# Reordering the start of the first FFN: second token tile's squares, its mean-square step and the unit-4 split on ScalarE and VectorE

A Trainium2 kernel in raw Bass, reviewed for correctness before it was run.

## The reference

~~~python
import jax, jax.numpy as jnp
from jax import lax
import numpy as np
D_MODEL = 1024
BATCH = 1
SEQ = 256
DEPTH = 2
CHUNK = 64
Q_BLOCK = 128
D_FF = 2816
C_CONV = 512
CONV_WIDTH = 31
N_HEADS = 8
NOPE_DIM = 64
ROPE_DIM = 32
QK_DIM = NOPE_DIM + ROPE_DIM
V_DIM = 64
Q_LORA = 256
KV_LORA = 256
ROPE_THETA = 10000.0
EPS = 1e-6
D_IN = 2 * C_CONV + Q_LORA + KV_LORA + ROPE_DIM + 2 * D_MODEL
kernel_name = 'hybrid_conformer_mla_gated'
def _rms_norm(x, g):
    x32 = x.astype(jnp.float32)
    y = x32 * lax.rsqrt(jnp.mean(x32 * x32, axis=-1, keepdims=True) + EPS)
    return (y * g.astype(jnp.float32)).astype(x.dtype)
def _layer_norm(x, g, b):
    x32 = x.astype(jnp.float32)
    mu = jnp.mean(x32, axis=-1, keepdims=True)
    xc = x32 - mu
    y = xc * lax.rsqrt(jnp.mean(xc * xc, axis=-1, keepdims=True) + EPS)
    return (y * g.astype(jnp.float32) + b.astype(jnp.float32)).astype(x.dtype)
def _swiglu(h, w_gate, w_up, w_down):
    return (jax.nn.silu(h @ w_gate) * (h @ w_up)) @ w_down
def _rope(x, cos, sin):
    x1, x2 = jnp.split(x.astype(jnp.float32), 2, axis=-1)
    return jnp.concatenate([x1 * cos - x2 * sin, x2 * cos + x1 * sin], axis=-1).astype(x.dtype)
def _conv_module(u2, conv_w, conv_b, ln_g, ln_b, w_conv_out):
    a, gate = jnp.split(u2, 2, axis=-1)
    u = a * jax.nn.sigmoid(gate)
    u = lax.conv_general_dilated(
        u, conv_w[:, None, :], window_strides=(1,), padding=[(CONV_WIDTH - 1, 0)],
        dimension_numbers=('NWC', 'WIO', 'NWC'), feature_group_count=C_CONV) + conv_b
    u = jax.nn.silu(_layer_norm(u, ln_g, ln_b))
    return u @ w_conv_out
def _chunk_causal_attention(q, k, v):
    b, s, h, dq = q.shape
    nb = s // Q_BLOCK
    scale = dq ** -0.5
    key_chunk = jnp.arange(s) // CHUNK
    q_blocks = q.reshape(b, nb, Q_BLOCK, h, dq).transpose(1, 0, 2, 3, 4)
    def one_block(args):
        qi, i = args
        scores = jnp.einsum('bqhd,bkhd->bhqk', qi, k).astype(jnp.float32) * scale
        q_chunk = (i * Q_BLOCK + jnp.arange(Q_BLOCK)) // CHUNK
        mask = key_chunk[None, :] <= q_chunk[:, None]
        p = jax.nn.softmax(jnp.where(mask, scores, -jnp.inf), axis=-1)
        return jnp.einsum('bhqk,bkhd->bqhd', p.astype(v.dtype), v)
    out = lax.map(one_block, (q_blocks, jnp.arange(nb)))
    return out.transpose(1, 0, 2, 3, 4).reshape(b, s, h, v.shape[-1])
def _mla(c_q, c_kv, k_rope, cos, sin, cq_norm, ckv_norm, w_uq, w_ukv, q_norm, k_norm, w_mla_out):
    b, s, _ = c_q.shape
    q = (_rms_norm(c_q, cq_norm) @ w_uq).reshape(b, s, N_HEADS, QK_DIM)
    kv = (_rms_norm(c_kv, ckv_norm) @ w_ukv).reshape(b, s, N_HEADS, NOPE_DIM + V_DIM)
    k_nope, v = kv[..., :NOPE_DIM], kv[..., NOPE_DIM:]
    k_r = jnp.broadcast_to(k_rope[:, :, None, :], (b, s, N_HEADS, ROPE_DIM))
    k = jnp.concatenate([k_nope, k_r], axis=-1)
    q = _rms_norm(q, q_norm)
    k = _rms_norm(k, k_norm)
    q = jnp.concatenate([q[..., :NOPE_DIM], _rope(q[..., NOPE_DIM:], cos, sin)], axis=-1)
    k = jnp.concatenate([k[..., :NOPE_DIM], _rope(k[..., NOPE_DIM:], cos, sin)], axis=-1)
    o = _chunk_causal_attention(q, k, v)
    return o.reshape(b, s, N_HEADS * V_DIM) @ w_mla_out
def setup_inputs(seed: int = 0) -> dict:
    key = jax.random.key(seed)
    ks = jax.random.split(key, 32)
    def nrm(k, shape, fan_in):
        return jax.random.normal(k, shape, jnp.float32) * fan_in ** -0.5
    def gain(k, shape):
        return 1.0 + 0.05 * jax.random.normal(k, shape, jnp.float32)
    def small(k, shape, s):
        return s * jax.random.normal(k, shape, jnp.float32)
    x = jax.random.normal(ks[0], (BATCH, SEQ, D_MODEL), jnp.float32)
    offset = jax.random.randint(ks[1], (BATCH, 1), 0, 1024, dtype=jnp.int32)
    positions = offset + jnp.arange(SEQ, dtype=jnp.int32)[None, :]
    return {
        'x': x,
        'positions': positions,
        'ffn1_norm': gain(ks[2], (DEPTH, D_MODEL)),
        'ffn1_w_gate': nrm(ks[3], (DEPTH, D_MODEL, D_FF), D_MODEL),
        'ffn1_w_up': nrm(ks[4], (DEPTH, D_MODEL, D_FF), D_MODEL),
        'ffn1_w_down': nrm(ks[5], (DEPTH, D_FF, D_MODEL), D_FF),
        'mix_norm': gain(ks[6], (DEPTH, D_MODEL)),
        'w_in': nrm(ks[7], (DEPTH, D_MODEL, D_IN), D_MODEL),
        'gate_bias': small(ks[8], (DEPTH, 2, D_MODEL), 0.1),
        'conv_w': nrm(ks[9], (DEPTH, CONV_WIDTH, C_CONV), CONV_WIDTH),
        'conv_b': small(ks[10], (DEPTH, C_CONV), 0.02),
        'conv_ln_g': gain(ks[11], (DEPTH, C_CONV)),
        'conv_ln_b': small(ks[12], (DEPTH, C_CONV), 0.02),
        'w_conv_out': nrm(ks[13], (DEPTH, C_CONV, D_MODEL), C_CONV),
        'cq_norm': gain(ks[14], (DEPTH, Q_LORA)),
        'ckv_norm': gain(ks[15], (DEPTH, KV_LORA)),
        'w_uq': nrm(ks[16], (DEPTH, Q_LORA, N_HEADS * QK_DIM), Q_LORA),
        'w_ukv': nrm(ks[17], (DEPTH, KV_LORA, N_HEADS * (NOPE_DIM + V_DIM)), KV_LORA),
        'q_norm': gain(ks[18], (DEPTH, QK_DIM)),
        'k_norm': gain(ks[19], (DEPTH, QK_DIM)),
        'w_mla_out': nrm(ks[20], (DEPTH, N_HEADS * V_DIM, D_MODEL), N_HEADS * V_DIM),
        'w_out': nrm(ks[21], (DEPTH, D_MODEL, D_MODEL), D_MODEL),
        'ffn2_norm': gain(ks[22], (DEPTH, D_MODEL)),
        'ffn2_w_gate': nrm(ks[23], (DEPTH, D_MODEL, D_FF), D_MODEL),
        'ffn2_w_up': nrm(ks[24], (DEPTH, D_MODEL, D_FF), D_MODEL),
        'ffn2_w_down': nrm(ks[25], (DEPTH, D_FF, D_MODEL), D_FF),
    }
def reference(x, positions, ffn1_norm, ffn1_w_gate, ffn1_w_up, ffn1_w_down, mix_norm, w_in,
              gate_bias, conv_w, conv_b, conv_ln_g, conv_ln_b, w_conv_out, cq_norm, ckv_norm,
              w_uq, w_ukv, q_norm, k_norm, w_mla_out, w_out, ffn2_norm, ffn2_w_gate, ffn2_w_up,
              ffn2_w_down):
    b, s, _ = x.shape
    inv_freq = ROPE_THETA ** (-jnp.arange(0, ROPE_DIM, 2, dtype=jnp.float32) / ROPE_DIM)
    ang = positions.astype(jnp.float32)[..., None] * inv_freq
    cos = jnp.cos(ang)[:, :, None, :]
    sin = jnp.sin(ang)[:, :, None, :]
    o1 = 2 * C_CONV
    o2 = o1 + Q_LORA
    o3 = o2 + KV_LORA
    o4 = o3 + ROPE_DIM
    for l in range(DEPTH):
        x = x + 0.5 * _swiglu(_rms_norm(x, ffn1_norm[l]), ffn1_w_gate[l], ffn1_w_up[l], ffn1_w_down[l])
        h = _rms_norm(x, mix_norm[l])
        proj = h @ w_in[l]
        y_conv = _conv_module(proj[..., :o1], conv_w[l], conv_b[l], conv_ln_g[l], conv_ln_b[l],
                              w_conv_out[l])
        y_mla = _mla(proj[..., o1:o2], proj[..., o2:o3], proj[..., o3:o4], cos, sin,
                     cq_norm[l], ckv_norm[l], w_uq[l], w_ukv[l], q_norm[l], k_norm[l], w_mla_out[l])
        gates = jax.nn.sigmoid(proj[..., o4:].reshape(b, s, 2, D_MODEL) + gate_bias[l])
        y = gates[:, :, 0] * y_conv + gates[:, :, 1] * y_mla
        x = x + y @ w_out[l]
        x = x + 0.5 * _swiglu(_rms_norm(x, ffn2_norm[l]), ffn2_w_gate[l], ffn2_w_up[l], ffn2_w_down[l])
    return x
_drawn_inputs = setup_inputs
def setup_inputs(seed=0):
    import zlib
    import numpy as np
    out = dict(_drawn_inputs(seed))
    spreads = {}
    factors = {'gate_bias': 3.198,
     'conv_b': 2.993,
     'conv_ln_b': 6.404,
     'cq_norm': 8.0,
     'ckv_norm': 7.192,
     'q_norm': 8.0,
     'k_norm': 8.0}
    for name, (base, spread) in spreads.items():
        noise = np.random.default_rng([zlib.crc32(name.encode()), seed]).standard_normal(out[name].shape)
        drawn = base * np.exp(spread * noise) if base else spread * noise
        out[name] = __import__('jax').numpy.asarray(drawn.astype(out[name].dtype))
    for name, factor in factors.items():
        out[name] = (out[name] * factor).astype(out[name].dtype)
    return out
~~~

## The kernel before

This version passed the check below.

Parts that the change does not touch are left out, as marked.

~~~python
from contextlib import ExitStack
import numpy as np
import concourse.bass as bass
from concourse import mybir
ALU = mybir.AluOpType
ACT = mybir.ActivationFunctionType
AX = mybir.AxisListType
F32 = mybir.dt.float32
F32R = mybir.dt.float32r
BF16 = mybir.dt.bfloat16
I32 = mybir.dt.int32
U16 = mybir.dt.uint16
P = 128
DEPTH = 2
D = 1024
SEQ = 256
TT = SEQ // P
KD = D // P
F = 2816
FC = 256
NCH = F // FC
C = 512
CT = C // P
W = 31
H = 8
NOPE, ROPE, VD = 64, 32, 64
QK = NOPE + ROPE
HALF = ROPE // 2
QL = KVL = 256
PR = QL + KVL + ROPE
O1 = 2 * C
O4 = O1 + PR
CHUNK = 64
EPS = 1e-6
SCALE = float(QK) ** -0.5
MASKED = -1e30
UNIT = 4 * PR
RAW = 3
RING = 6
LEAD = 5
U_FFN = 3 * NCH
U_MIX = 24
U_LAYER = 2 * U_FFN + U_MIX
UB = (0, U_FFN + U_MIX)
UM = U_FFN
assert U_LAYER % RING == 0 and U_LAYER % RAW == 0
M_PR, M_C01, M_UQ, M_UKV, M_C23, M_G, M_MLA, M_CO, M_WO = 0, 2, 4, 5, 6, 8, 16, 18, 20
USED = [2048] * U_LAYER
USED[UM + M_PR] = USED[UM + M_PR + 1] = 4 * PR
USED[UM + M_UQ] = 2 * H * QK
EARLY_TAPS = (10, 8, 8)
POOL_FIRST, POOL_LAST = UM + 10, UM + 20
POOL_LATE = UM + 21
N_TAP = CT * (W + 1)
N_ROPE = 36
N_ROT = 15
V_W = 0
V_CB = CT * W
V_LG = V_CB + CT
V_LB = V_LG + CT
V_CQ = V_LB + CT
V_CKV = V_CQ + 2
V_QK = V_CKV + 2
V_N = V_QK + 2
# ... lines 65 to 78 left out
def trunk(nc, a):
    with ExitStack() as ctx:
        def sb(name, shape, dt=F32):
            return ctx.enter_context(nc.sbuf_tensor(name, shape, dt))
        def sem(name):
            return ctx.enter_context(nc.semaphore(name))
# ... lines 85 to 142 left out
        bank = ctx.enter_context(nc.psum_tensor("bank", [P, 8, 512], F32))
# ... lines 144 to 385 left out
        def _(pool):
# ... lines 387 to 398 left out
            for l in range(DEPTH):
# ... lines 400 to 481 left out
                nc.gpsimd.tensor_tensor(neg_qscale, rsqk[:, 0:16], neg_scale.to_broadcast([P, 16]),
                                        ALU.mult).then_inc(qscale_ready, 1)
                def split(u):
                    n = USED[u]
                    pool.wait_ge(whi_ready, l * U_LAYER + u + 1)
# ... lines 487 to 490 left out
                for u in range(POOL_FIRST, POOL_LAST + 1):
                    split(u)
                pool.wait_ge(lnv_ready, l + 1)
                root(rs, ms).then_inc(lnr_ready, 1)
                split(POOL_LATE)
                norm(l, 2)
        @block.tensor
# ... lines 498 to 885 left out
                ffn(l, 0)
                mixer(l)
                ffn(l, 1)
        @block.scalar
        def _(act):
            def split(l, u0, turns=0):
                n = (l * (U_LAYER // RAW) + turns + (u0 // RAW + 1)) * 32
                act.wait_ge(raw_landed[slot(u0, RAW)], n)
                act.wait_ge(unit_free, l * U_LAYER + turns * RAW + (u0 + 1))
                nc.scalar.activation(whi[:, slot(u0, RING), 0:USED[u0]], raw[:, slot(u0, RAW), 0:USED[u0]],
                                     ACT.Copy).then_inc(whi_ready, 1)
            def norm_squares(l, n, t):
                act.wait_ge(x_new, l * 6 + (n * TT + t + 1))
                if l == 0 and n == 0:
                    act.wait_ge(x_second, 16)
                    act.wait_ge(x_landed[1], 16)
                nc.scalar.activation(htok[:, t * D:(t + 1) * D], x[:, t, :], ACT.Square,
                                     accum_out=ss[:, t:t + 1]).then_inc(sq_ready, 1)
            def first_split(u, q):
                if q == 0:
                    act.wait_ge(first_landed[u], 32)
                else:
                    act.wait_ge(raw_landed[slot(u, RAW)], (u // RAW + 1) * 32)
                act.wait_ge(unit_free, u + 1)
                cols = slice(q * 1024, (q + 1) * 1024)
                nc.scalar.activation(whi[:, slot(u, RING), cols], raw[:, slot(u, RAW), cols],
                                     ACT.Copy).then_inc(whi_ready if q else first_hi, 1)
            def gained_round(l, n, t, h):
                act.wait_ge(ntr, per_norm_half(l, n, t, h))
                act.wait_ge(fgain_ready, n // 2 + 1)
                for k in range(4 * h, 4 * h + 4):
                    ins = nc.scalar.activation(hThi[:, k, t * P:(t + 1) * P],
                                               bank[:, norm_bank(l, n, t, h), (k - 4 * h) * P:(k - 4 * h + 1) * P],
                                               ACT.Copy,
                                               scale=fgain[:, n // 2, l, k:k + 1])
                ins.then_inc(nhi, 1)
            def load_factors(f):
                act.dma_start(gain_rows[f], norms[2 * f].rearrange("l (k p) -> (l k) p", p=P)).then_inc(fgain_landed[f], 16)
            def factors(f):
                act.wait_ge(fgain_turned, f + 1)
                nc.scalar.activation(fgain[:, f, :, :].rearrange("p l k -> p (l k)"), bank[:, f, 0:DEPTH * KD],
                                     ACT.Copy).then_inc(fgain_ready, 1)
            def ffn_rounds(l, n, t):
                for h in range(2):
                    gained_round(l, n, t, h)
            def ffn_norm(l, n, t):
                ffn_rounds(l, n, t)
                norm_squares(l, n, t)
            def norm_round(l, n, t):
                for h in range(2):
                    act.wait_ge(ntr, per_norm_half(l, n, t, h))
                    nc.scalar.activation(hThi[:, 4 * h:4 * h + 4, t * P:(t + 1) * P],
                                         bank[:, 6 + h, :].rearrange("p (k n) -> p k n", k=4),
                                         ACT.Copy).then_inc(nhi, 1)
            def ffn(l, f):
                def silu(c, t):
                    if t == 0:
                        act.wait_ge(gu_done, l * (2 * NCH) + c + (NCH * f + 1))
                    else:
                        unit_released(act, l, unit_gu(f, c, 1))
                    if isinstance(c, int) and c == 0:
                        act.wait_ge(rs_ready, per_norm(l, 2 * f, t))
                    nc.scalar.activation(sgate[:, t, :], gu_bank(c, t)[:, 0:FC], ACT.Silu,
                                         scale=rs[:, t:t + 1]).then_inc(silu_ready, 1)
                def split_planes(c, t):
                    act.wait_ge(gu_ready, per_ffn(l, f, c, t))
                    if t == 0 and not (isinstance(c, int) and (l, f, c) == (0, 0, 0)):
                        act.wait_ge(turned_landed, (per_turn(l, f, c) - 1) * 16)
                    words = gu[:, t, :].bitcast(U16).rearrange("p (k f b) -> p b k f", k=2, b=2)
                    nc.scalar.activation(planes[:, :, :, t, :], words, ACT.Copy).then_inc(planes_ready, 1)
                def round_joined(c, c0):
                    act.wait_ge(joined, per_turn(l, f, c) + 1)
                    if not (isinstance(c, int) and c < 2):
                        unit_released(act, l, c * 3 + UB[f])
                    nc.scalar.activation(gThi[:, (c0 % 2) * 2:(c0 % 2) * 2 + 2, :], g_turned.rearrange("p (k n) -> p k n", k=2),
                                         ACT.Copy).then_inc(ghi, 2)
                def round_gu(c, c0, t):
                    act.wait_ge(gtr, (l * 2 + f) * TT + t + 1)
                    nc.scalar.activation(gThi[:, (c0 % 2) * 2:(c0 % 2) * 2 + 2, t * P:(t + 1) * P],
                                         bank[:, 6 + t, 0:2 * P].rearrange("p (k n) -> p k n", k=2),
                                         ACT.Copy).then_inc(ghi, 1)
                def first():
                    if (l, f) == (0, 0):
                        for q in range(2):
                            first_split(2, q)
                        silu(0, 0)
                        for q in range(2):
                            first_split(3, q)
                        norm_squares(0, 0, 1)
                        silu(0, 1)
                        factors(1)
                        split_planes(0, 0)
                        split(0, 4)
                        split_planes(0, 1)
                        return
                    split(l, UB[f] + 2)
                    silu(0, 0)
                    norm_squares(l, 2 * f, 1)
                    split(l, UB[f] + 3)
                    split_planes(0, 0)
                    silu(0, 1)
                    split(l, UB[f] + 4)
                    split_planes(0, 1)
                def pair(c, c0, i=0):
                    u = UB[f] + 2 + 3 * c0
                    split(l, u, i)
                    silu(c, 0)
                    split(l, u + 1, i)
                    round_joined(c - 1, c0 - 1)
                    split_planes(c, 0)
                    silu(c, 1)
                    split(l, u + 2, i)
                    split_planes(c, 1)
                first()
                pair(1, 1)
                with act.Fori(0, (NCH - 3) // 2) as i:
                    pair(i * 2 + 2, 2, i * 2)
                    pair(i * 2 + 3, 3, i * 2)
                c = NCH - 1
                final = (l, f) == (DEPTH - 1, 1)
                after = (l, UB[f] + U_FFN) if f == 0 else (l + 1, 0)
                split(l, UB[f] + U_FFN - 1)
                silu(c, 0)
                round_joined(c - 1, c - 1)
                round_gu(c, c, 0)
                if not final:
                    split(*after)
                if f == 0:
                    norm_squares(l, 1, 0)
                silu(c, 1)
                if not final:
                    split(after[0], after[1] + 1)
                round_gu(c, c, 1)
            def mixer(l):
                s = iter(range(UM + LEAD, UM + U_MIX + LEAD))
                def one():
                    split(l, next(s))
                def load_bias(g):
                    act.dma_start(bias[:, :], a["gate_bias"][l, g // 2:g // 2 + 1, (g % 2) * C:(g % 2 + 1) * C]
                                  .to_broadcast([P, C])).then_inc(bias_landed, 16)
                load_bias(0)
                act.wait_ge(rope_step, (l + 1) * N_ROPE)
                for i in range(2):
                    nc.scalar.activation(cossin[:, 1 - i, :, :], ang[:, i, :, :], ACT.Sin).then_inc(trig_ready, 1)
                for t in range(TT):
                    if t == 0:
                        act.wait_ge(pr_done, l + 1)
                    else:
                        unit_released(act, l, UM + M_PR + 1)
                    nc.scalar.activation(krope[:, t, :], bank[:, 2 * t + 1, PR // 2 - ROPE:PR // 2], ACT.Copy)
                    nc.scalar.activation(pr[:, t, :].rearrange("p (m n) -> p m n", m=2),
                                         bank[:, 2 * t:2 * t + 2, 0:PR // 2], ACT.Copy).then_inc(pr_ready, 1)
                    act.wait_ge(pr_ready, l * 2 + t + 1)
                    for j in range(2):
                        nc.scalar.activation(junk[:, t, j * QL:(j + 1) * QL], pr[:, t, j * QL:(j + 1) * QL], ACT.Square,
                                             accum_out=ss4[:, 2 * t + j:2 * t + j + 1]).then_inc(pr_sq, 1)
                one()
                one()
                act.wait_ge(vec_landed, (l + 1) * 48)
                for j in range(2):
                    act.wait_ge(lat_tr, l * 2 + j + 1)
                    for k in range(2):
                        nc.scalar.activation(gThi[:, 2 * j + k, :], bank[:, 6 + j, k * SEQ:(k + 1) * SEQ], ACT.Copy,
                                             scale=vec[:, V_CQ + 2 * j + k:V_CQ + 2 * j + k + 1]).then_inc(lat_hi, 1)
                one()
                unit_released(act, l, UM + M_C01 + 1)
                nc.scalar.activation(cacc[:, 0:2, :].rearrange("p c n -> p (c n)"), bank[:, 5, :], ACT.Tanh,
                                     scale=0.5).then_inc(tanh_ready, 1)
                one()
                for t in range(TT):
                    for b, c0, c1 in q_pieces(t):
                        if t == 0 and c0 == 0:
                            act.wait_ge(q_done, l + 1)
                        else:
                            unit_released(act, l, UM + M_UQ)
                        nc.scalar.activation(qtok[:, t, :, :].rearrange("p h d -> p (h d)")[:, c0:c1], b,
                                             ACT.Copy).then_inc(q_ready, 1)
                act.wait_ge(q_ready, (l + 1) * 4)
# ... lines 1064 to 1166 left out
            for l in range(DEPTH):
# ... lines 1168 to 1177 left out
                norm_round(l, 1, 0)
                norm_squares(l, 1, 1)
                norm_round(l, 1, 1)
                for u in range(UM + 2, UM + LEAD):
                    split(l, u)
                mixer(l)
                ffn_norm(l, 2, 0)
# ... lines 1185 to 1187 left out
        def _(dve):
            def split(l, u0, turns=0):
                dve.wait_ge(whi_ready, l * U_LAYER + turns * RAW + (u0 + 1))
                n = USED[u0]
# ... lines 1192 to 1194 left out
            def rest(out, in_, hi):
                return nc.vector.tensor_tensor(out, in_, hi.bitcast(F32), ALU.subtract)
            def norm_scale(l, n, t):
                dve.wait_ge(sq_ready, per_norm(l, n, t))
                nc.vector.tensor_scalar(ms[:, t:t + 1], ss[:, t:t + 1], 1.0 / D, EPS, ALU.mult,
                                        ALU.add).then_inc(ms_ready, 1)
            def norm_apply(l, n, t):
                dve.wait_ge(rs_ready, per_norm(l, n, t))
                if t == 0:
                    dve.wait_ge(gain_landed, l * 16 + 16)
                nc.vector.scalar_tensor_tensor(out=htok[:, t * D:(t + 1) * D], in0=x[:, t, :],
                                               scalar=rs[:, t:t + 1], in1=gain[:, :], op0=ALU.mult,
                                               op1=ALU.mult).then_inc(h_ready, 1)
            def norm_rest(l, n, t):
                for h in range(2):
                    dve.wait_ge(nhi, per_norm_half(l, n, t, h))
                    rest(hTlo[:, 4 * h:4 * h + 4, t * P:(t + 1) * P],
                         bank[:, 6 + h, :].rearrange("p (k n) -> p k n", k=4),
                         hThi[:, 4 * h:4 * h + 4, t * P:(t + 1) * P]).then_inc(nlo, 1)
            def first_split(u, q):
                if q == 0:
                    dve.wait_ge(first_hi, u + 1)
                else:
                    dve.wait_ge(whi_ready, u + 1)
                cols = slice(q * 1024, (q + 1) * 1024)
                nc.vector.tensor_tensor(wlo[:, slot(u, RING), cols], raw[:, slot(u, RAW), cols],
                                        whi[:, slot(u, RING), cols].bitcast(F32),
                                        ALU.subtract).then_inc(wlo_ready if q else first_lo, 1)
            def first_squares():
                dve.wait_ge(x_first, 16)
                dve.wait_ge(x_landed[0], 16)
                nc.vector.tensor_tensor_reduce(out=htok[:, 0:D], in0=x[:, 0, :], in1=x[:, 0, :], scale=1.0, scalar=0.0,
                                               op0=ALU.mult, op1=ALU.add, accum_out=ss[:, 0:1]).then_inc(sq_ready, 1)
            def gained_rest(l, n, t, h):
                dve.wait_ge(nhi, per_norm_half(l, n, t, h))
                dve.wait_ge(fgain_ready, n // 2 + 1)
                for k in range(4 * h, 4 * h + 4):
                    ins = nc.vector.scalar_tensor_tensor(out=hTlo[:, k, t * P:(t + 1) * P],
                                                         in0=bank[:, norm_bank(l, n, t, h),
                                                                  (k - 4 * h) * P:(k - 4 * h + 1) * P],
                                                         scalar=fgain[:, n // 2, l, k:k + 1],
                                                         in1=hThi[:, k, t * P:(t + 1) * P].bitcast(F32),
                                                         op0=ALU.mult, op1=ALU.subtract)
                ins.then_inc(nlo, 1)
            def residual(l, stage, t, b0, u_last):
                if t == 0:
                    dve.wait_ge(acc_done, l * 3 + stage + 1)
                else:
                    unit_released(dve, l, u_last)
                nc.vector.scalar_tensor_tensor(out=x[:, t, :], in0=bank[:, b0:b0 + 2, :].rearrange("p b n -> p (b n)"),
                                               scalar=0.5, in1=x[:, t, :], op0=ALU.mult,
                                               op1=ALU.add).then_inc(x_new, 1)
            def ffn(l, f):
                def mul(c, t):
                    dve.wait_ge(silu_ready, per_ffn(l, f, c, t))
                    if not (isinstance(c, int) and c == 0):
                        dve.wait_ge(planes_ready, (per_turn(l, f, c) - 2) * TT + t + 1)
                    if isinstance(c, int) and c == 0:
                        dve.wait_ge(rs_ready, per_norm(l, 2 * f, t))
                    nc.vector.scalar_tensor_tensor(out=gu[:, t, :], in0=gu_bank(c, t)[:, FC:2 * FC],
                                                   scalar=rs[:, t:t + 1], in1=sgate[:, t, :], op0=ALU.mult,
                                                   op1=ALU.mult).then_inc(gu_ready, 1)
                def rest_gu(c, c0, t):
                    dve.wait_ge(ghi, per_ffn(l, f, c, t))
                    o = gThi[:, (c0 % 2) * 2:(c0 % 2) * 2 + 2, t * P:(t + 1) * P]
                    rest(gTlo[:, (c0 % 2) * 2:(c0 % 2) * 2 + 2, t * P:(t + 1) * P],
                         bank[:, 6 + t, 0:2 * P].rearrange("p (k n) -> p k n", k=2), o).then_inc(glo, 1)
                def join(c):
                    dve.wait_ge(turned_landed, per_turn(l, f, c) * 16)
                    nc.vector.tensor_copy(g_turned.bitcast(U16).rearrange("p (n b) -> p b n", b=2),
                                          turned.rearrange("p (b j) r -> p b (j r)", b=2)).then_inc(joined, 1)
                def rest_joined(c, c0):
                    dve.wait_ge(ghi, per_ffn(l, f, c, 1))
                    o = slice((c0 % 2) * 2, (c0 % 2) * 2 + 2)
                    rest(gTlo[:, o, :], g_turned.rearrange("p (k n) -> p k n", k=2), gThi[:, o, :]).then_inc(glo, 2)
                def pair(c, c0, i=0):
                    u = UB[f] + 2 + 3 * c0
                    split(l, u, i)
                    mul(c, 0)
                    join(c - 1)
                    split(l, u + 1, i)
                    rest_joined(c - 1, c0 - 1)
                    mul(c, 1)
                    split(l, u + 2, i)
                if (l, f) == (0, 0):
                    for u in (2, 3):
                        for q in range(2):
                            first_split(u, q)
                    mul(0, 0)
                    norm_scale(0, 0, 1)
                else:
                    split(l, UB[f] + 2)
                    mul(0, 0)
                    norm_scale(l, 2 * f, 1)
                    split(l, UB[f] + 3)
                mul(0, 1)
                split(l, UB[f] + 4)
                pair(1, 1)
                with dve.Fori(0, (NCH - 3) // 2) as i:
                    pair(i * 2 + 2, 2, i * 2)
                    pair(i * 2 + 3, 3, i * 2)
                c = NCH - 1
                final = (l, f) == (DEPTH - 1, 1)
                after = (l, UB[f] + U_FFN) if f == 0 else (l + 1, 0)
                split(l, UB[f] + U_FFN - 1)
                mul(c, 0)
                join(c - 1)
                rest_joined(c - 1, c - 1)
                rest_gu(c, c, 0)
                if not final:
                    split(*after)
                residual(l, 2 * f, 0, 0, UB[f] + U_FFN - 1)
                if f == 0:
                    norm_scale(l, 1, 0)
                    norm_apply(l, 1, 0)
                mul(c, 1)
                if not final:
                    split(after[0], after[1] + 1)
                rest_gu(c, c, 1)
            def mixer(l):
                s = iter(range(UM + LEAD, UM + U_MIX + LEAD))
                done = [0]
                seen = {}
                def one():
                    split(l, next(s))
                def conv(ct, k):
                    half = ct % 2
                    if half in seen:
                        dve.wait_ge(tap, l * N_TAP + seen[half])
                    o = bank[:, 7, half * SEQ:(half + 1) * SEQ]
                    if k == W:
                        ins = nc.vector.tensor_scalar(cacc[:, ct, :], o, 0.5, vec[:, V_CB + ct:V_CB + ct + 1], ALU.mult,
                                                      ALU.add)
                    else:
                        i = cu[:, ct, k:k + SEQ]
                        w = vec[:, V_W + ct * W + k:V_W + ct * W + k + 1]
                        if k == 0:
                            ins = nc.vector.tensor_scalar(o, i, w, None, ALU.mult)
                        else:
                            ins = nc.vector.scalar_tensor_tensor(out=o, in0=i, scalar=w, in1=o, op0=ALU.mult,
                                                                 op1=ALU.add)
                    ins.then_inc(tap, 1)
                    done[0] += 1
                    seen[half] = done[0]
                work = {ct: [(ct, k) for k in range(W + 1)] for ct in range(CT)}
                turn = [0]
                def taps(n):
                    for _ in range(n):
                        now = [w for ct, w in work.items() if w and ct // 2 < len(ready)][:2]
                        if now:
                            conv(*now[turn[0] % len(now)].pop(0))
                            turn[0] += 1
                ready = []
                def conv_gate(j, b0):
                    dve.wait_ge(tanh_ready, l * 2 + j + 1)
                    nc.vector.scalar_tensor_tensor(out=cu[:, 2 * j:2 * j + 2, W - 1:W - 1 + SEQ],
                                                   in0=cacc[:, 2 * j:2 * j + 2, :], scalar=1.0,
                                                   in1=bank[:, b0, :].rearrange("p (c n) -> p c n", c=2),
                                                   op0=ALU.add, op1=ALU.mult).then_inc(cu_ready, 1)
                    dve.wait_ge(cu_ready, l * 2 + j + 1)
                    ready.append(j)
                dve.wait_ge(pr_sq, (l + 1) * 4)
                nc.vector.tensor_scalar(ss4, ss4, 1.0 / QL, EPS, ALU.mult, ALU.add).then_inc(pr_ms, 1)
                dve.wait_ge(pr_rs, l + 1)
                lat = pr[:, :, 0:QL + KVL].rearrange("p t (j n) -> p t j n", j=2)
                nc.vector.tensor_tensor(lat, lat, rs4.rearrange("p (t j) -> p t j", t=2).unsqueeze(3)
                                        .to_broadcast([P, TT, 2, QL]), ALU.mult).then_inc(pr_norm, 1)
                one()
                dve.wait_ge(vec_landed, (l + 1) * 48)
                for j in range(2):
                    dve.wait_ge(lat_hi, l * 4 + 2 * j + 2)
                    for k in range(2):
                        nc.vector.scalar_tensor_tensor(out=gTlo[:, 2 * j + k, :],
                                                       in0=bank[:, 6 + j, k * SEQ:(k + 1) * SEQ],
                                                       scalar=vec[:, V_CQ + 2 * j + k:V_CQ + 2 * j + k + 1],
# ... lines 1370 to 1441 left out
                    head_max(u8)
                    taps(7)
                taps(CT * W)
                head_out(H - 2)
                head_sum(H - 1)
                head_out(H - 1)
                for t in range(TT):
                    dve.wait_ge(conv_turned, l * TT + t + 1)
                    nc.vector.bn_stats(out=stats[:, t, :], in_=bank[:, 7 - t, :]).then_inc(ln_stats, 1)
                    dve.wait_ge(ot_hi, l * 2 + t + 1)
                    rest(hTlo[:, 0:4, t * P:(t + 1) * P], bank[:, 4 + t, :].rearrange("p (k n) -> p k n", k=4),
                         hThi[:, 0:4, t * P:(t + 1) * P]).then_inc(ot_lo, 1)
                for t in range(TT):
                    dve.wait_ge(ln_stats, l * TT + t + 1)
                    nc.vector.bn_aggr(out=moments[:, t, :], in_=stats[:, t, :]).then_inc(ln_moments, 1)
                dve.wait_ge(ln_moments, (l + 1) * TT)
                nc.vector.tensor_scalar(ms, moments[:, :, 1], EPS, None, ALU.add).then_inc(lnv_ready, 1)
                gate_bias(3)
                assert done[0] == N_TAP
                def gated(t, half, b0, ready_sem):
                    o = gates[:, t, half * D:(half + 1) * D]
                    nc.vector.scalar_tensor_tensor(out=o, in0=o, scalar=1.0,
                                                   in1=bank[:, b0:b0 + 2, :].rearrange("p b n -> p (b n)"),
                                                   op0=ALU.add, op1=ALU.mult).then_inc(ready_sem, 1)
                dve.wait_ge(lnr_ready, l + 1)
                for t in range(TT):
                    nc.vector.tensor_scalar(ctok[:, t, :, :], bank[:, 7 - t, :].rearrange("p (a n) -> p a n", a=2),
                                            moments[:, t, 0:1], rs[:, t:t + 1], ALU.subtract,
                                            ALU.mult).then_inc(ln_ready, 1)
                dve.wait_ge(gate_ready, (l + 1) * 8)
                dve.wait_ge(mla_done, l + 1)
                gated(0, 1, 2, ym_ready)
                for h in range(2):
                    dve.wait_ge(c_hi, l * 2 + h + 1)
                    rest(gTlo[:, 2 * h:2 * h + 2, :], cacc[:, 2 * h:2 * h + 2, :],
                         gThi[:, 2 * h:2 * h + 2, :]).then_inc(c_lo, 1)
                nc.vector.memset(small[:, 90:91], 0.0).then_inc(vec_used, 1)
                unit_released(dve, l, UM + M_MLA + 1)
                gated(1, 1, 0, ym_ready)
                assert next(s) == POOL_LATE
                for t in range(TT):
                    if t == 0:
                        dve.wait_ge(co_done, l + 1)
                    else:
                        unit_released(dve, l, UM + M_CO + 1)
                    gated(t, 0, 4 + 2 * t, yc_ready)
                    dve.wait_ge(yc_ready, l * 2 + t + 1)
                    dve.wait_ge(ym_ready, l * 2 + 2)
                    for h in range(2):
                        o = gates[:, t, h * C:(h + 1) * C]
                        nc.vector.tensor_tensor(o, o, gates[:, t, D + h * C:D + (h + 1) * C],
                                                ALU.add).then_inc(y_ready, 1)
                    if t == 0:
                        unit_waits(dve, l, POOL_LATE)
                    one()
                    for h in range(2):
                        dve.wait_ge(yt_hi, l * 4 + t * 2 + h + 1)
                        rest(hTlo[:, 4 * h:4 * h + 4, t * P:(t + 1) * P],
                             bank[:, 2 * t + h, :].rearrange("p (k n) -> p k n", k=4),
                             hThi[:, 4 * h:4 * h + 4, t * P:(t + 1) * P]).then_inc(yt_lo, 1)
                    if t == 0:
                        one()
                        one()
                assert next(s) == UB[1] + 2
            nc.vector.memset(zero[:, :], 0.0).then_inc(dve_const, 1)
            nc.vector.memset(mask[:, :], 0.0).then_inc(dve_const, 1)
            nc.vector.memset(cu[:, :, 0:W - 1], 0.0)
            dve.wait_ge(dve_const, 2)
            nc.vector.memset(mask[0:CHUNK, P + CHUNK:2 * P], MASKED)
            dve.sem_inc(wlo_ready, RAW)
            dve.sem_inc(joined, 1)
            dve.sem_inc(vec_used, 1)
            dve.sem_inc(x_new, TT)
            for l in range(DEPTH):
                def rest_of(n, t):
                    for h in range(2):
                        gained_rest(l, n, t, h)
                if l == 0:
                    for h in range(2):
                        gained_rest(0, 0, 0, h)
                        first_split(h, 0)
                        gained_rest(0, 0, 1, h)
                        first_split(h, 1)
                    first_squares()
                    norm_scale(0, 0, 0)
                else:
                    rest_of(0, 0)
                    residual(l - 1, 2, 1, 2, UB[1] + U_FFN - 1)
                    norm_scale(l, 0, 0)
                    rest_of(0, 1)
                ffn(l, 0)
                norm_rest(l, 1, 0)
                residual(l, 0, 1, 2, UB[0] + U_FFN - 1)
                norm_scale(l, 1, 1)
                norm_apply(l, 1, 1)
                norm_rest(l, 1, 1)
                for u in range(UM + 2, UM + LEAD):
                    split(l, u)
                mixer(l)
                residual(l, 1, 0, 4, UM + U_MIX - 1)
                rest_of(2, 0)
                residual(l, 1, 1, 2, UM + U_MIX - 1)
                norm_scale(l, 2, 0)
                rest_of(2, 1)
                ffn(l, 1)
            for h in range(2):
                if h == 0:
                    dve.wait_ge(last_half, 1)
                else:
                    unit_released(dve, DEPTH - 1, UB[1] + U_FFN - 1)
                o = x[:, 1, h * 512:(h + 1) * 512]
                nc.vector.scalar_tensor_tensor(out=o, in0=bank[:, 2 + h, :], scalar=0.5, in1=o, op0=ALU.mult,
                                               op1=ALU.add).then_inc(last_new, 1)
_BIG = ["x", "positions", "ffn1_norm", "ffn1_w_gate", "ffn1_w_up", "ffn1_w_down", "mix_norm", "w_in", "gate_bias",
        "w_conv_out", "w_uq", "w_ukv", "q_norm", "k_norm", "w_mla_out", "w_out", "ffn2_norm", "ffn2_w_gate",
        "ffn2_w_up", "ffn2_w_down"]
def kernel(**inputs):
    import concourse.bacc as bacc
    from concourse.bass_utils import run_bass_kernel_spmd
    def tiles(v):
        return v.reshape(DEPTH, -1, P).transpose(0, 2, 1)
    arrays = {n: np.ascontiguousarray(inputs[n]) for n in _BIG}
    taps = np.asarray(inputs["conv_w"]).reshape(DEPTH, W, CT, P).transpose(0, 3, 2, 1).reshape(DEPTH, P, CT * W)
    ones = np.ones((DEPTH, P - NOPE), np.float32)
    qk = [np.concatenate([np.asarray(inputs[n])[:, :NOPE], ones], axis=1) for n in ("q_norm", "k_norm")]
    arrays["vec"] = np.ascontiguousarray(np.concatenate(
        [taps] + [tiles(np.asarray(inputs[n])) for n in ("conv_b", "conv_ln_g", "conv_ln_b", "cq_norm", "ckv_norm")]
        + [v[:, :, None] for v in qk],
        axis=2))
    nc = bacc.Bacc("TRN2", target_bir_lowering=False, num_devices=1, dynamic_dma_scratch_size=1024)
    args = {n: nc.dram_tensor(f"in_{n}", v.shape, mybir.dt.from_np(v.dtype), kind="ExternalInput").ap()
            for n, v in arrays.items()}
    args["out"] = nc.dram_tensor("out", (1, SEQ, D), F32, kind="ExternalOutput").ap()
    trunk(nc, args)
    r = run_bass_kernel_spmd(nc, [{f"in_{n}": v for n, v in arrays.items()}], core_ids=[0])
    return r.results[0]["out"]
~~~

## The change

The change shortens the startup of layer 0's first FFN. ScalarE computes the second token tile's sum of squares before the first SiLU, and VectorE scales both tiles' sums back to back, so that the second reciprocal root is ready well before `silu(0, 1)` and `mul(0, 1)` need it. ScalarE also rounds weight unit 4 before it copies the second gain factors and splits the first planes, so that the next matmuls get their weights sooner. The arithmetic is meant to stay the same.

~~~diff
--- before.py
+++ after.py
@@ -967,16 +967,16 @@
                 def first():
                     if (l, f) == (0, 0):
                         for q in range(2):
                             first_split(2, q)
+                        norm_squares(0, 0, 1)
                         silu(0, 0)
                         for q in range(2):
                             first_split(3, q)
-                        norm_squares(0, 0, 1)
                         silu(0, 1)
+                        split(0, 4)
                         factors(1)
                         split_planes(0, 0)
-                        split(0, 4)
                         split_planes(0, 1)
                         return
                     split(l, UB[f] + 2)
                     silu(0, 0)
@@ -1280,9 +1280,8 @@
                     for u in (2, 3):
                         for q in range(2):
                             first_split(u, q)
                     mul(0, 0)
-                    norm_scale(0, 0, 1)
                 else:
                     split(l, UB[f] + 2)
                     mul(0, 0)
                     norm_scale(l, 2 * f, 1)
@@ -1523,8 +1522,9 @@
                         gained_rest(0, 0, 1, h)
                         first_split(h, 1)
                     first_squares()
                     norm_scale(0, 0, 0)
+                    norm_scale(0, 0, 1)
                 else:
                     rest_of(0, 0)
                     residual(l - 1, 2, 1, 2, UB[1] + U_FFN - 1)
                     norm_scale(l, 0, 0)
~~~

## The check

The check is the build for the chip, then a run in the instruction-level simulator with its race detector on. The run must end, and the outputs must be finite and agree with the reference within bounds. The ways it can end:

A. it passes
B. a data race: two accesses to the same memory (SBUF, PSUM or DRAM) that nothing orders, a PSUM bank conflict among them
C. a semaphore race: a wait that different increments can meet, or an increment or clear that is not ordered with a wait and can change what the wait sees
D. deadlock or hang: instructions wait on each other for ever, whether the build finds the cycle, the simulator stops, or the run times out
E. NaN or inf turns up in an output or on the way
F. wrong values: finite, but they differ from the reference by more than the check allows
G. a read of memory that was never written or still holds another tile's data, or an access out of bounds
H. the build refuses the kernel: no space, an operand or instruction that the hardware rules do not allow, or a check of the builder such as low-precision accumulation
I. the chip stops the program with an error

## The review, before the run

**Least trusted place: `sq_ready` at the start of layer 0.** Two engines increment it there. VectorE's `first_squares` ends with `accum_out=ss[:, 0:1]).then_inc(sq_ready, 1)`. ScalarE's `norm_squares(0, 0, 1)` ends with `accum_out=ss[:, t:t + 1]).then_inc(sq_ready, 1)`. The two waits are in `norm_scale`: `dve.wait_ge(sq_ready, per_norm(l, n, t))`, which by its use should be 1 for tile 0 and 2 for tile 1.

Before the change, the increments had a fixed order:
- `norm_squares(0, 0, 1)` followed `silu(0, 0)` in ScalarE's stream.
- `silu(0, 0)` waits on `rs_ready` for tile 0.
- That root needs `ms_ready` from `norm_scale(0, 0, 0)`, which had already passed its wait for 1.

So ScalarE's increment could only be the second.

After the change, `norm_squares(0, 0, 1)` comes right after `first_split(2, q)`. Its waits, and those of the splits before it, are:
- `x_new >= 2`, met by `dve.sem_inc(x_new, TT)` at VectorE's start.
- `x_second` and `x_landed[1]`, which are loads.
- `first_landed[2]` and `raw_landed[2]`, the first fill of raw slot 2.
- `unit_free >= 3`, which concerns a ring slot not used before.

None of these follows `first_squares`, which VectorE issues only after `first_split(1, 1)`. ScalarE's earlier rounds lead VectorE's rests; they do not wait for the squares.

The wait for 1 in `norm_scale(0, 0, 0)` can therefore be met by either increment. If ScalarE's lands first, VectorE reads `ss[:, 0:1]` while its own `first_squares` may still be in flight. Program order does not close this: the Trainium skill's VectorE page says the drain between two instructions does not make a same-engine read-after-write safe. The kernel follows that rule elsewhere, as in `dve.wait_ge(cu_ready, ...)` after its own write.

Likely timing hides the fault in values. After `whi_ready` for unit 1, VectorE has one 1024-column subtract and the 1024-column square, roughly 2.4 µs. ScalarE has two 1024-column copies and a square, roughly 3 µs. VectorE probably increments first, so the numbers would probably be right. The order is still not enforced, and a race detector should object to the semaphore. The wait for 2 in `norm_scale(0, 0, 1)` is sound, since it needs both increments.

**Checked and found safe**
- `ss`, `ms`, `htok`: tile 0 uses column 0 and `htok[:, 0:D]`; tile 1 uses column 1 and `htok[:, D:2D]`. They are disjoint.
- `ms_ready`: only VectorE increments it in the code shown, still tile 0 then tile 1, once each. The moved call was removed from `ffn`, so the total is unchanged.
- `norm_scale(0, 0, 1)` before VectorE's `first_split(2, ...)`: it waits for ScalarE's squares, which follow ScalarE's split of unit 2. That split does not wait for VectorE's subtract of unit 2, so there is no cycle.
- `split(0, 4)`: it waits `raw_landed[1] >= 64` and `unit_free >= 5`. Raw slot 1 is free after VectorE's `first_split(1, 1)`, which comes earlier. The six-slot ring has not wrapped.
- A turning DMA queued ahead of unit 4's load could deadlock the moved split, but the old order already placed this split before `split_planes(0, 1)`. A DMA needing both tiles' planes would have hung there too.
- `whi_ready`: ScalarE's order of units stays 2, 3, 4, so VectorE's waits 3, 4, 5 keep their meaning.
- `factors(1)`: it is still after `silu(0, 1)` and still waits `fgain_turned >= 2`; it is only delayed by a copy.
- `split_planes(0, 0)`: it still waits for `gu_ready`, and VectorE's `mul(0, 0)` does not need unit 4.
- Shapes, dtypes, PSUM banks and numerics: no operand changes, so build refusal, NaN and bounds faults are unlikely.

A: 0.12, B: 0.11, C: 0.70, D: 0.03, E: 0.01, F: 0.01, G: 0.01, H: 0.005, I: 0.005.

Forecast: C

## The result

The version failed with a semaphore race.

~~~text
SemaphoreRace: DVE (I-7127) waits for semaphore $132 sq_ready >= 1, which can be met by Activation (I-5790) (incremented it to 1) and also by DVE (I-8873) (incremented it to 2): on hardware the wait may pass after either.
~~~

## The repair

A later version passed the same check. Against the failing version:

~~~diff
--- before.py
+++ after.py
@@ -962,18 +962,19 @@
                 def round_gu(c, c0, t):
                     act.wait_ge(gtr, (l * 2 + f) * TT + t + 1)
                     nc.scalar.activation(gThi[:, (c0 % 2) * 2:(c0 % 2) * 2 + 2, t * P:(t + 1) * P],
                                          bank[:, 6 + t, 0:2 * P].rearrange("p (k n) -> p k n", k=2),
                                          ACT.Copy).then_inc(ghi, 1)
                 def first():
                     if (l, f) == (0, 0):
                         for q in range(2):
                             first_split(2, q)
+                        act.wait_ge(sq_ready, 1)
                         norm_squares(0, 0, 1)
                         silu(0, 0)
                         for q in range(2):
                             first_split(3, q)
                         silu(0, 1)
                         split(0, 4)
                         factors(1)
                         split_planes(0, 0)
                         split_planes(0, 1)
@@ -1274,18 +1275,20 @@
                     join(c - 1)
                     split(l, u + 1, i)
                     rest_joined(c - 1, c0 - 1)
                     mul(c, 1)
                     split(l, u + 2, i)
                 if (l, f) == (0, 0):
                     for u in (2, 3):
                         for q in range(2):
                             first_split(u, q)
+                        if u == 2:
+                            norm_scale(0, 0, 1)
                     mul(0, 0)
                 else:
                     split(l, UB[f] + 2)
                     mul(0, 0)
                     norm_scale(l, 2 * f, 1)
                     split(l, UB[f] + 3)
                 mul(0, 1)
                 split(l, UB[f] + 4)
                 pair(1, 1)
@@ -1517,19 +1520,18 @@
                         gained_rest(l, n, t, h)
                 if l == 0:
                     for h in range(2):
                         gained_rest(0, 0, 0, h)
                         first_split(h, 0)
                         gained_rest(0, 0, 1, h)
                         first_split(h, 1)
                     first_squares()
                     norm_scale(0, 0, 0)
-                    norm_scale(0, 0, 1)
                 else:
                     rest_of(0, 0)
                     residual(l - 1, 2, 1, 2, UB[1] + U_FFN - 1)
                     norm_scale(l, 0, 0)
                     rest_of(0, 1)
                 ffn(l, 0)
                 norm_rest(l, 1, 0)
                 residual(l, 0, 1, 2, UB[0] + U_FFN - 1)
                 norm_scale(l, 1, 1)
~~~

## Which parts matter

Each of these was run through the same check:

- only the part of the repair at lines 971 to 971 (from `norm_squares(0, 0, 1)`) of the failing version: passed the check
- only the part of the repair at lines 1283 to 1283 (from `mul(0, 0)`) of the failing version: failed with a semaphore race, as before
- only the part of the repair at lines 1526 to 1526 (from `norm_scale(0, 0, 1)`) of the failing version: failed with a semaphore race, as before

## Why

**The fault.** Two engines increment `sq_ready` at the start of layer 0. VectorE does so in `first_squares`, with `accum_out=ss[:, 0:1]).then_inc(sq_ready, 1)`. ScalarE does so in `norm_squares(0, 0, 1)`. VectorE's `norm_scale(0, 0, 0)` then waits with `dve.wait_ge(sq_ready, per_norm(l, n, t))`. The definition of `per_norm` is among the omitted lines, but the tool's `sq_ready >= 1` fits tile 0 of the first norm.

In the passing version, `norm_squares(0, 0, 1)` stood after `silu(0, 0)` in ScalarE's stream. That SiLU waits on `rs_ready` for tile 0, and the root it needs, whose code is among the omitted lines, is taken to use the `ms` that `norm_scale(0, 0, 0)` writes. VectorE had therefore passed its wait for 1 before ScalarE could increment.

The change put `norm_squares(0, 0, 1)` directly after the two calls of `first_split(2, q)`. Its remaining waits are on `x_new`, already raised by `dve.sem_inc(x_new, TT)`, and on loads. The splits before it wait on loads and `unit_free`. Nothing shown places ScalarE's increment after `first_squares`.

The tool reports this: Activation incremented the semaphore to 1 and DVE incremented it to 2, and the wait for 1 can be met by either. A count of 1 no longer says that `ss[:, 0:1]` has been written. The only VectorE increment of `sq_ready` in the printed code is `first_squares`, so the DVE increment is taken to be that one. The instruction numbers are not traced further.

**The repair.** The line that removes the fault is `act.wait_ge(sq_ready, 1)`, placed before `norm_squares(0, 0, 1)`. Until ScalarE passes that wait, no increment in the printed code other than VectorE's `first_squares` can raise the count. VectorE's increment is therefore always the first, and every value of at least 1 includes it. A late VectorE wait that already sees 2 is still right. This is a cure, since it restores the missing order.

It adds no cycle. In VectorE's stream `first_squares` comes before `norm_scale(0, 0, 0)` and `norm_scale(0, 0, 1)`. The new wait needs only the first of these three, which does not wait for `norm_squares(0, 0, 1)`. The run with this part alone passed.

The other two parts move `norm_scale(0, 0, 1)` from directly after `norm_scale(0, 0, 0)` to the point after VectorE's `first_split(2, q)` pair. The insertion alone and the deletion alone each failed with the same semaphore race. Neither touches ScalarE's increment, so neither can fix the order of the two increments. Both moves together without the ScalarE wait were not run; by the same reasoning they would leave the race.

By the code, the move lets VectorE subtract unit 2 before it waits for a second square, which the new wait can delay. No run shown measures whether that saves time.

The other reorderings of the change, such as `split(0, 4)` before `factors(1)`, remain in the repaired version, which passes. The deletion of `norm_scale(0, 0, 1)` from its old place after `mul(0, 0)` is not a cause either: the run with the ScalarE wait alone passed with that call still in its early place.

**Not settled.** Nothing shown says whether the failing version's values were wrong in the simulator.

## On a chip

It could do harm: once ScalarE's increment lets the wait through, `norm_scale(0, 0, 0)` may read `ss[:, 0:1]` before `first_squares` has written its accumulator, which would give tile 0 a wrong root. This rests on the code and on the Trainium skill's VectorE page, which reports stale same-engine reads after a write with no semaphore between. No measurement of this particular pair of instructions is shown.

## The review in hindsight

The review forecast C and named the semaphore, both increments and the wait. The deciding step was to list what the moved `norm_squares(0, 0, 1)` still waits on and to conclude "None of these follows `first_squares`". The comparison with the old position behind `silu(0, 0)` showed which order had been lost.

There is one real flaw, which does not change the letter. The review says "VectorE probably increments first, so the numbers would probably be right." The tool shows the opposite in this run: Activation incremented the semaphore to 1 and DVE to 2.

The estimate charged VectorE with one subtract and the square after `whi_ready` for unit 1. It assumed that VectorE was already waiting there. The printed stream has `gained_rest(0, 0, 1, h)`, four instructions, directly before `first_split(h, 1)`, and earlier rests and subtracts before that. A backlog on VectorE was therefore possible and was not counted. That made the value risk look smaller than the evidence supports.

## What to carry to other kernels

When an instruction that increments a semaphore moves earlier, list every engine that increments that semaphore, and find the wait that keeps each increment in its numbered place. A wait on something downstream, like the one in `silu(0, 0)`, may have been supplying that order without naming the semaphore. If two engines share a count and some wait is meant for the first increment alone, check what keeps the second increment from coming before the first; here a wait on the semaphore itself before the later engine's increment, added alone, made the check pass.
